# A change to a kernel

A Trainium2 kernel in Tile. Each change is traced through the code before it is run; then its result is given, and at the end why.

## The inputs

From the reference program:

~~~python
D_MODEL = 1024
BATCH = 1
SEQ = 2048
DEPTH = 2
CONV_WIDTH = D_MODEL // 2
CONV_HEADS = 8
CONV_K = 3
POOL_WIDTH = D_MODEL // 2
POOL_WINDOWS = (2, 4, 8, 16)
POOL_GROUPS = len(POOL_WINDOWS)
POOL_GROUP_DIM = POOL_WIDTH // POOL_GROUPS
MIX_WIDTH = CONV_WIDTH + POOL_WIDTH
IN_COLS = 4 * CONV_WIDTH + 2 * POOL_WIDTH
NORM_EPS = 1e-6
kernel_name = "hybrid_shortconv_pool_parallel_adaln"
_drawn_inputs = setup_inputs
def setup_inputs(seed: int = 0) -> dict:
    key = jax.random.key(seed)
    ks = jax.random.split(key, 12)
    f32 = jnp.float32
    x = jax.random.normal(ks[0], (BATCH, SEQ, D_MODEL), f32)
    c = jax.random.normal(ks[1], (BATCH, D_MODEL), f32)
    w_ada = jax.random.normal(ks[2], (DEPTH, D_MODEL, 3 * D_MODEL), f32) * D_MODEL ** -0.5
    b_ada = 0.01 * jax.random.normal(ks[3], (DEPTH, 3 * D_MODEL), f32)
    g_pre = 1.0 + 0.02 * jax.random.normal(ks[4], (DEPTH, D_MODEL), f32)
    w_in = jax.random.normal(ks[5], (DEPTH, D_MODEL, IN_COLS), f32) * D_MODEL ** -0.5
    w_conv = jax.random.normal(ks[6], (DEPTH, CONV_K, CONV_WIDTH), f32) * CONV_K ** -0.5
    w_pool = jax.random.normal(ks[7], (DEPTH, POOL_GROUPS, POOL_GROUP_DIM, POOL_GROUP_DIM), f32) * POOL_GROUP_DIM ** -0.5
    pool_scale = 1.0 + 0.1 * jax.random.normal(ks[8], (DEPTH, POOL_WIDTH), f32)
    w_out = jax.random.normal(ks[9], (DEPTH, MIX_WIDTH, D_MODEL), f32) * MIX_WIDTH ** -0.5
    g_post = 1.0 + 0.02 * jax.random.normal(ks[10], (DEPTH, D_MODEL), f32)
    return {"x": x, "c": c, "w_ada": w_ada, "b_ada": b_ada, "g_pre": g_pre, "w_in": w_in,
            "w_conv": w_conv, "w_pool": w_pool, "pool_scale": pool_scale,
            "w_out": w_out, "g_post": g_post}
def setup_inputs(seed=0):
    import zlib
    import numpy as np
    out = dict(_drawn_inputs(seed))
    spreads = {}
    factors = {'b_ada': 2.823, 'g_post': 3.656}
    for name, (base, spread) in spreads.items():
        noise = np.random.default_rng([zlib.crc32(name.encode()), seed]).standard_normal(out[name].shape)
        drawn = base * np.exp(spread * noise) if base else spread * noise
        out[name] = __import__('jax').numpy.asarray(drawn.astype(out[name].dtype))
    for name, factor in factors.items():
        out[name] = (out[name] * factor).astype(out[name].dtype)
    return out
~~~

## The kernel

This version passes the check below. Parts that the changes do not touch are left out, as marked.

~~~python
from contextlib import ExitStack, contextmanager
import concourse.bass as bass
import concourse.tile as tile
from concourse import mybir
from concourse._compat import with_exitstack
F32 = mybir.dt.float32
F32R = mybir.dt.float32r
AF = mybir.ActivationFunctionType
ALU = mybir.AluOpType
P = 128
D = 1024
T = 2048
DEPTH = 2
KT = D // P
KH = KT // 2
HS = 512
# ... lines 17 to 19 left out
NCG = 4
# ... lines 21 to 26 left out
EXTRA = (2, 6)
@with_exitstack
def trunk(ctx: ExitStack, tc: tile.TileContext, xt, c, wada, vec, rcp, win, wupt, wpool, wout, out):
    nc = tc.nc
    const = ctx.enter_context(tc.tile_pool(name="const", bufs=1))
    slots = ctx.enter_context(tc.tile_pool(name="slots", bufs=1))
    held = {}
    @contextmanager
    def working(t, r, n, w, v):
        with ExitStack() as st:
            for name, bufs in (("t", t), ("r", r), ("l", n), ("w", w), ("v", v)):
                if bufs:
                    held[name] = st.enter_context(tc.tile_pool(name=name + str(t), bufs=bufs, reuse_waits="tile"))
# ... lines 40 to 45 left out
    def half(name, dtype=F32):
        return held["r"].tile([P, HS], dtype, tag="r", name=name)
    def landing(name, dtype=F32):
        return held["l"].tile([P, HS], dtype, tag="l", name=name)
    def slot(i, shape, name, dtype=F32R):
        return slots.tile(shape, dtype, tag=f"q{i}", name=name)
# ... lines 52 to 71 left out
    wu = {
        (l, g): dram.tile([P, KT, P], F32, name=f"wu{l}_{g}") for l in range(DEPTH) for g in range(NCG)
    }
    x1 = [dram.tile([P, KT, TB], F32, name=f"x1_{b}") for b in range(NB)]
    yin = {(l, b): dram.tile([P, KT, TB], F32, name=f"yin{l}_{b}") for l in range(DEPTH) for b in range(NB)}
    late = [dram.tile([P, KH, 3, HS], F32, name=f"late{n}") for n in range(DEPTH * NB)]
    sums = {
        (l, n): dram.tile([P, 2, 4, KH * P], F32R, name=f"sums{l}_{n}") for l in range(DEPTH) for n in range(3 * NCG)
    }
    ysp = {
        (l, b): dram.tile([P, KT, TB], F32, name=f"ysp{l}_{b}") for l in range(DEPTH) for b in range(NB)
# ... lines 83 to 85 left out
    E2, E1 = 0.7, 1.22
    class Work:
        def __init__(self):
# ... lines 89 to 113 stand in the diff
        else:
            e_hi.tensor_copy(hi, src)
        e_lo.tensor_tensor(lo, src, hi.bitcast(F32), op=ALU.subtract)
    class Weights:
# ... lines 118 to 138 stand in the diff
    def load_first(src, dst, raw, defer):
        raw = raw.rearrange("p (a b) -> p a b", b=P)
        nc.sync.dma_start(raw, src)
        parts = [
            lambda n=n: split(raw[:, n * KH : (n + 1) * KH], dst[n][:, 0], dst[n][:, 1], nc.scalar, nc.gpsimd)
            for n in range(2)
        ]
        parts[0]()
        defer.append(parts[1])
# ... lines 148 to 152 left out
    def ada_fin(l, kind, k0, k1):
# ... lines 154 to 156 left out
        nc.vector.tensor_tensor(mod[:, l, s], mod[:, l, s], vecs[:, l, V_ADA + s.start : V_ADA + s.stop], op=ALU.add)
        if kind == 1:
            nc.vector.scalar_tensor_tensor(
                apre[:, l, ks], mod[:, l, s], 1.0, vecs[:, l, V_PRE + k0 : V_PRE + k1], op0=ALU.add, op1=ALU.mult
            )
        elif kind == 2:
            nc.vector.tensor_tensor(gg[:, l, ks], mod[:, l, s], vecs[:, l, V_POST + k0 : V_POST + k1], op=ALU.mult)
    def ada_task(l, j):
        w = []
        def load():
            for n in range(2):
                w.append(landing("adaw"))
                nc.sync.dma_start(w[n], wada[l, j][:, n * HS : (n + 1) * HS])
        def steps():
            for n, m in enumerate((mod, mod2)):
                nc.vector.scalar_tensor_tensor(
# ... lines 173 to 184 stand in the diff
        nc.vector.scalar_tensor_tensor(r, a, 1.5, r, op0=ALU.add, op1=ALU.mult)
    def rsqrt_steps(ps, n, r):
        v = half("rs_v")[:, :n]
        a = half("rs_a")[:, :n]
        nc.scalar.activation(a, ps, AF.Ln, bias=epsc)
        nc.scalar.activation(v, ps, AF.Identity, bias=epsc)
# ... lines 191 to 193 left out
        yield 3 * E2
    def rsqrt_short(ps, n, r, between=None):
        for i, _ in enumerate(rsqrt_steps(ps, n, r)):
            if i == 0 and between is not None:
                between()
        return r
    def mean_split(acc):
        ah, al = half("ah", F32R), half("al", F32R)
        split(acc, ah, al, nc.scalar, nc.vector)
        return ah, al
    def mean_mm(parts):
        ps = aux("ps_stat")
        for i in range(2):
            nc.tensor.matmul(ps, lhsT=ones, rhs=parts[i], start=i == 0, stop=i == 1)
        return ps
    def add_square(accs, s, src):
        if s not in accs:
            accs[s] = half("acc")
            nc.scalar.activation(accs[s], src, AF.Square)
            return 0
        q = half("sq")
        nc.scalar.activation(q, src, AF.Square)
        nc.vector.tensor_tensor(accs[s], accs[s], q, op=ALU.add)
        return E2
# ... lines 218 to 227 left out
    xstat = {}
    ry = {}
    def x_stat_task(b, s, k, accs, later):
        t = []
        def load():
# ... lines 233 to 245 stand in the diff
        nc.scalar.activation(hi, u, AF.Identity, bias=mod[:, l, k : k + 1])
    def prenorm_lo(hi, lo, l, k, u):
        nc.vector.scalar_tensor_tensor(lo, u, mod[:, l, k : k + 1], hi.bitcast(F32), op0=ALU.add, op1=ALU.subtract)
    PASSES = ((0, 0), (0, 1), (1, 0))
    def mm_k(ws, ps, rhs, k, first, last, passes=PASSES, end=(1, 0)):
        for wi, ri in passes:
            for s in range(len(ps)):
                nc.tensor.matmul(
                    ps[s],
                    lhsT=ws[k // KH][:, wi, k % KH, :],
                    rhs=rhs(k, ri, s),
                    start=first and (wi, ri) == PASSES[0],
# ... lines 258 to 263 left out
    def mix_task(l, g, n, later):
        raw = []
        def load():
            raw.append(landing("wupt"))
            nc.sync.dma_start(raw[0].rearrange("p (a b) -> p a b", b=P), wupt[l, g][:, n * KH : (n + 1) * KH])
        def steps():
            ps = aux("ps_wu")
            for k in range(KH):
                o = slice(k * P, (k + 1) * P)
                nc.tensor.matmul(ps[:, o], lhsT=raw[0][:, o], rhs=wp[l][:, g, :], start=True, stop=True)
            def keep():
                t = half("wk")
                nc.scalar.copy(t, ps)
# ... lines 277 to 283 stand in the diff
    def w_src(l, kind, i, half=None):
        w = wu[l, i] if kind == "up" else win[l, COL[kind] + i]
        return w if half is None else w[:, half * KH : (half + 1) * KH]
    def sum_task(l, n, u):
        kind, i = PAIRS[n]
# ... lines 289 to 291 left out
        def load():
            for h in (0, 1):
                rs.append(pair(landing(f"raw{h}", F32R)))
                for row in (1, 0):
                    src = w_src(l, PAIR_OF[kind][row], i)[:, h * KH + 2 * u : h * KH + 2 * u + 2]
                    nc.sync.dma_start(rs[h][:, 1 - row].bitcast(F32).rearrange("p (a b) -> p a b", b=P), src)
        def steps():
            r0, r1 = [t.bitcast(F32) for t in rs]
            x, xh = pair(half("s13", F32R)), pair(half("s13h", F32R))
            xf = x.bitcast(F32)
            tt = nc.vector.tensor_tensor
            a21, a11, a22, a12 = r0[:, 0], r0[:, 1], r1[:, 0], r1[:, 1]
            tt(xf[:, 0], a21, a22, op=ALU.add)
# ... lines 305 to 314 stand in the diff
            dst = sums[l, n]
            nc.gpsimd.dma_start(dst[:, 0, 0:4:2, cols].bitcast(F32), xh.bitcast(F32))
            nc.gpsimd.dma_start(dst[:, 1, 0:4:2, cols].bitcast(F32), xf)
# ... lines 318 to 324 stand in the diff
    IN_ORDER = [(kind, i) for i in range(NCG) for kind in ("ua", "up", "ca", "gp", "ba", "ga")]
    def windows(l, b, g, u):
        nc.vector.tensor_copy(hu[l][:, g, :], u[:, TB : TB + HALO])
        cur, w = u, 1
        while w < WINDOWS[g]:
            nxt = tmp("win")
            lo = 2 * w - 1
            nc.vector.tensor_tensor(nxt[:, lo:], cur[:, lo:], cur[:, lo - w : HALO + TB - w], op=ALU.add)
# ... lines 333 to 335 left out
        if b == 0:
            e = half("edge")[:, :HALO]
            nc.vector.tensor_tensor(e, cur[:, HALO : 2 * HALO], rc[:, g, :], op=ALU.mult)
        nc.vector.scalar_tensor_tensor(pd, pd, 1.0 / w, u[:, HALO:], op0=ALU.mult, op1=ALU.subtract)
# ... lines 340 to 353 left out
    class Later:
        def __init__(self):
            self.now, self.q = 0, []
        def __call__(self, n, f):
            self.q.append((self.now + n, f))
# ... lines 359 to 364 left out
        def flush(self):
            while self.q:
                self.tick()
    def in_phase(l, b, hrhs, tasks, later, started, yplaces, wplaces):
        y = [[None] * NH for _ in range(KT)]
        us, usb, zt, ct = {}, {}, {}, {}
        halves = lambda o, n: range(o, o + n, HS)
# ... lines 372 to 378 stand in the diff
            nc.vector.tensor_copy(u[:, :HALO], hu[l][:, g, :])
            for h, ps in zip(halves(o, n), pss):
                nc.scalar.copy(u[:, HALO + h : HALO + h + HS], ps)
            yield 0.2
            us[g] = yield from windows(l, b, g, u)
        def use_gp(g, o, n, pss):
            m = us[g]
# ... lines 386 to 392 stand in the diff
        def use_ua(i, o, n, pss):
            if o == 0:
# ... lines 395 to 401 stand in the diff
                ct[i] = tmp("cv")
                nc.vector.tensor_copy(zt[i][:, :2], hz[l][:, i, :])
            z = zt[i]
            for h, ps in zip(halves(o, n), pss):
                nc.vector.tensor_tensor(z[:, 2 + h : 2 + h + HS], ps, usb[i][:, h : h + HS], op=ALU.mult)
                yield E2
            if o + n == TB:
                nc.vector.tensor_copy(hz[l][:, i, :], z[:, TB : TB + 2])
            yield from conv(l, i, ct[i][:, o : o + n], z, o, n)
        def use_ba(i, o, n, pss):
            for h, ps in zip(halves(o, n), pss):
                t = ct[i][:, h : h + HS]
                nc.vector.tensor_tensor(t, ps, t, op=ALU.mult)
                yield E2
        def use_ga(i, o, n, pss):
            t = ct[i][:, o : o + n]
# ... lines 418 to 424 stand in the diff
        use = {"up": use_up, "gp": use_gp, "ua": use_ua, "ca": use_ca, "ba": use_ba, "ga": use_ga}
        order = START_ORDER
        pss, wss = started
# ... lines 428 to 434 stand in the diff
            kind, i = order[n]
            for _ in use[kind](i, 0, HS, [pss[n]]):
                pass
        for part in (range(0, 3), range(3, first)):
            ps1 = {n: bank("ps_in") for n in part} if part[0] == 0 else {}
            for n, k in [(n, k) for k in range(KT) for n in part] if ps1 else [(n, k) for n in part for k in range(KT)]:
                if n not in ps1:
# ... lines 442 to 448 stand in the diff
                if part[0]:
                    later.tick()
                    work.run(0.6)
                if k == KT - 1:
                    kind, i = order[n]
                    work.q.append(use[kind](i, HS, HS, [ps1[n]]))
# ... lines 455 to 465 stand in the diff
            m = 2 * (n - first)
            for k in range(KT):
# ... lines 468 to 480 stand in the diff
        later.flush()
        return lambda k: y[k]
    PRODUCTS = (
        ("A11", "B11"), ("S2", "T2"), ("S3", "T3"), ("S1", "T1"), ("A12", "B21"), ("A22", "T4"), ("S4", "B22"),
    )
    EARLY = ("B11", "T2", "T3", "T1")
# ... lines 487 to 499 stand in the diff
                n, (a, _) = m // 7, PRODUCTS[m % 7]
                kind, i = PAIRS[n]
                if a in SUM:
                    ops[m] = slot(ring[m % len(ring)], [P, 2, KH, P], "ws")
                    nc.gpsimd.dma_start(ops[m].rearrange("p a b c -> p a (b c)"), sums[l, n][:, :, SUM[a]])
                else:
                    row, part = QUARTER[a]
                    raws[m] = held["w"].tile([P, HS], F32, tag="w", name="raw")
                    nc.sync.dma_start(
# ... lines 509 to 522 stand in the diff
        def put_y(k, t):
            if k == NCG - 1:
# ... lines 525 to 529 left out
        mult, add = ALU.mult, ALU.add
        tt = nc.vector.tensor_tensor
        def after_a(i, z, second, v, d):
            tt(second[:, hi], v, second[:, hi], op=mult)
            nc.vector.tensor_copy(hz[l][:, i, :], z[:, TB : TB + 2])
            ct[i] = tmp("cv")[:, :TB]
            yield E2 + 0.1
            yield from conv(l, i, ct[i], z, 0, TB)
        def after_b(i, t, second, v):
            tt(t[:, hi], v, t[:, hi], op=mult)
            yield E2
            tt(t, t, second, op=mult)
            put_y(i, t)
            yield E1
        def after_p(i, u, second):
            pd = yield from windows(l, b, i, u)
# ... lines 546 to 553 stand in the diff
        for f in fills[:4]:
# ... lines 555 to 561 stand in the diff
                z = tmp("z")
                nc.vector.tensor_copy(z[:, :2], hz[l][:, i, :])
# ... lines 564 to 570 left out
            for p, (_, hn) in enumerate(PRODUCTS):
                m = 7 * n + p
                load(m + 1 + LOAD)
                ps = bank("ps_in") if p < 4 else (a, c, d)[p - 4]
                for k in range(KH):
                    for wi, ri in PASSES:
                        nc.tensor.matmul(
                            ps, lhsT=ops[m][:, wi, k, :], rhs=h[hn][k][:, ri, :],
                            start=p < 4 and k == 0 and (wi, ri) == (0, 0), stop=k == KH - 1 and (wi, ri) == (1, 0),
                            skip_group_check=p > 3,
                        )
                later.tick()
                free = 2.5
                if n == 0:
                    if p in (0, 1):
                        for f in fills[4 + 4 * p : 8 + 4 * p]:
                            f[1]()
                            free -= E2
# ... lines 589 to 602 stand in the diff
                    c = ps
                    tt(second[:, hi], c, v, op=add)
                    free -= E2
                elif p == 3:
                    d = ps
                    tt(second[:, hi], d, second[:, hi], op=add)
                    free -= E2
                elif p == 4 and kind == "P":
                    nc.scalar.copy(u[:, HALO : HALO + HS], a)
                elif p == 5:
                    tt(second[:, lo], c, v, op=add)
                    free -= E2
                    if kind == "A":
                        tt(second[:, lo], a, second[:, lo], op=mult)
                        free -= E2
                    else:
                        nc.scalar.activation(second, second, AF.Silu)
                    if kind == "B":
                        mix.drain()
                        t = ct[i]
                        tt(t[:, lo], a, t[:, lo], op=mult)
                        free -= E2
                elif p == 6:
                    if kind == "P":
                        tt(u[:, HALO + HS :], d, v, op=add)
                        mix.q.append(after_p(i, u, second))
                    else:
                        tt(v, d, v, op=add)
# ... lines 631 to 638 stand in the diff
        return kept
    OUT_ORDER = [0, 4, 1, 5, 2, 6, 7, 3]
    def log_exp():
        nc.scalar.preload_act_table_set("natural_log_exp_and_others")
    def y_fills(l, b, yplaces):
        y = [[None] * NH for _ in range(KT)]
        raws = {}
        def load(k, s):
            raws[k, s] = landing("yraw")
            nc.sync.dma_start(raws[k, s], yin[l, b][:, k, s * HS : (s + 1) * HS])
        def settle(k, s, kept):
            t = y[k][s] = slot(yplaces[k][s], [P, 2, HS], "y")
            src = kept[k][:, s * HS : (s + 1) * HS] if k in kept else raws.pop((k, s))
            split(src, t[:, 0], t[:, 1], nc.scalar, nc.vector)
        return y, load, settle
    def out_phase(l, b, y, nl, nb, ws, hplaces, lplaces):
        log_exp()
        h = {name: [None] * KH for name in EARLY + LATE}
        hp = iter(hplaces)
        spill = late[l * NB + b]
        tt = nc.vector.tensor_tensor
        accs = {}
# ... lines 661 to 663 left out
        def settle(t, raw):
            split(raw, t[:, 0], t[:, 1], nc.scalar, nc.vector)
        def operands(k):
            xs = []
            def load():
                for kk in (k, k + KH):
                    xs.append(tmp("xin")[:, :TB])
                    nc.sync.dma_start(xs[-1], x_src(nl, kk, nb * TB, TB))
            def steps():
                a, c = xs
                sh = lambda kk: mod[:, nl, kk : kk + 1]
                for t, kk in ((c, k + KH), (a, k)):
                    nc.vector.scalar_tensor_tensor(t, t, apre[:, nl, kk : kk + 1], rn, op0=ALU.mult, op1=ALU.mult)
                    yield E1
                b11, t1, t3, t2 = [place(k, name, hp) for name in ("B11", "T1", "T3", "T2")]
                r1, r3, r2 = [half(n) for n in ("r1", "r3", "r2")]
                nc.scalar.activation(c, c, AF.Identity, bias=sh(k + KH))
# ... lines 681 to 739 stand in the diff
            def load():
                spare[name, k] = landing("late")
                nc.sync.dma_start(spare[name, k], spill[:, k, n])
            def fin():
                t = h[name][k] = slot(p, [P, 2, HS], "h")
                settle(t, spare.pop((name, k)))
            return load, fin
        fills = [fill(n, name, k) for n, name in enumerate(LATE) for k in range(KH)]
        st = {}
        def opening(p):
            if p == 0:
                for _ in evict(KT - 1, ps):
                    pass
            if p == 1:
                st["parts"] = [mean_split(accs.pop(s)) for s in range(NH)]
            if p == 3:
                st["mean"] = [mean_mm(parts) for parts in st["parts"]]
                for s in range(NH):
                    ry[l, b, s] = rsqrt_short(st["mean"][s], HS, half("ry"))
        return h, fills, opening
    def finish_tasks(l, b, later):
        accs = {}
        def task(s, k):
            e = []
            def load():
                e.extend([landing("fin"), landing("fin")])
                nc.sync.dma_start(e[0], ysp[l, b][:, k, s * HS : (s + 1) * HS])
# ... lines 767 to 774 stand in the diff
                nc.gpsimd.dma_start(x1[b][:, k, s * HS : (s + 1) * HS], e[1])
                first = s not in accs
# ... lines 777 to 790 stand in the diff
        log_exp()
        pending = []
        def finish(yg, nt, o, xs, r):
            for q in range(4):
# ... lines 795 to 797 left out
                nc.vector.tensor_tensor(t, t, g, op=ALU.add)
# ... lines 799 to 801 left out
        for part, (po, n) in enumerate(((0, HS), (HS, HS // 2), (HS + HS // 2, HS // 2))):
            o = n0 + po
            if part == 0:
                yg = [wide("yg", n) for _ in range(4)]
            else:
                yg = [half("yg").rearrange("p (a b) -> p a b", b=n) for _ in range(4)]
            acc = half("yacc")[:, :n]
            xs = []
            pst = aux("ps_stat")[:, :n]
# ... lines 811 to 816 stand in the diff
                        ws.settle(2 * j + i // KH + 3)
                    mm_k(
                        [ws.ws[2 * j], ws.ws[2 * j + 1]], [ps],
                        lambda k, ri, s: y[k][po // HS][:, ri, po % HS : po % HS + n], k, i == 0, i == KT - 1,
                    )
                    if part == 2 and j == KT - 1 and i == 5:
                        nc.tensor.matmul(pst, lhsT=onesf, rhs=acc, start=True, stop=False)
                if j == 0 and pending:
                    pending.pop()()
                if part == 0 and j == 3:
                    for q in range(4):
                        xs.append(slot(spare[q], [P, 2, n], "xl", F32) if q < 3 else wide("xl", n))
                        nc.sync.dma_start(xs[q], x_pair(l, q, o, n))
                if part == 2 and j == KT - 1:
                    sq = half("sq")[:, :n]
                    nc.scalar.activation(sq, ps, AF.Square)
# ... lines 833 to 835 left out
                else:
                    sq = half("sq")[:, :n]
# ... lines 838 to 855 left out
    def start(l):
# ... lines 857 to 905 left out
        def load_group(n):
# ... lines 907 to 910 left out
            raw = slot((18, 19, 26, 27)[n - 2], [P, D], "raw", F32) if 2 <= n < 6 else tmp("raw")[:, :D]
# ... lines 912 to 950 left out
        for n in range(KT):
# ... lines 952 to 979 left out
            if n == KT - 2:
                parts = half("ah", F32R), half("al", F32R)
# ... lines 982 to 1002 left out
    def out_weights(l, places, raw=None):
        return Weights([wout[l, j][:, n * KH : (n + 1) * KH] for j in range(KT) for n in range(2)], places, raw)
    with working(9, 4, 4, 3, 0):
        with tc.manual_schedule(engines={E.DVE, E.PE, E.Activation}):
            hrhs, started = start(0)
        with tc.manual_schedule():
            later = Later()
            tasks = [mix_task(0, g, n, later) for g in range(1, NCG) for n in range(2)]
            tasks += [ada_task(0, 2 * KT + k) for k in range(KT)]
            tasks += [call_task(lambda: ada_fin(0, 2, 0, KT), 0.3)]
            tasks += [sum_task(0, n, u) for n, u in units]
            tasks += [call_task(lambda: load_wpool(1), 0.1)]
            tasks += [sum_task(1, n, u) for n, u in mine("AB")[: 2 * EXTRA[0]]]
            tasks += [mix_task(1, g, n, later) for g in range(NCG) for n in range(2)]
            accs = {}
            tasks += [x_stat_task(1, s, k, accs, later) for s in range(NH) for k in range(KT)]
            y0 = in_phase(0, 0, hrhs, tasks, later, started, yplaces, wplaces)
# ... lines 1020 to 1025 stand in the diff
            h, fills, opening = out_phase(*blocks[n - 1], y, l, b, ws, hplaces, lplaces)
            ring = wplaces[:2] + yorder[:4] + wplaces[2:3]
            hp = {}
            it = iter(hplaces)
            for k in range(KH):
                for name in ("B11", "T1", "T3", "T2"):
                    hp[name, k] = next(it)
            it = iter(lplaces)
            for name in LATE:
                for k in range(KH):
                    hp[name, k] = next(it)
            later = Later()
            tasks = finish_tasks(*blocks[n - 1], later)
# ... lines 1039 to 1044 left out
            if (l, b) == (1, 0):
                tasks = [sum_task(1, n_, u) for n_, u in sorted(rest)[2 * EXTRA[1] :]] + tasks
# ... lines 1047 to 1049 left out
            old = ring
            after = [old[(nu + m) % len(old)] for m in range(len(old))]
            places = [hp[name, k] for name in EARLY for k in range(KH)]
            late_places = [hp[name, k] for name in LATE for k in range(KH)]
            d = dict(zip(PLACED, places))
# ... lines 1055 to 1057 left out
            if last:
                ws = out_weights(l, after + late_places[:9], lambda: landing("raw"))
            else:
                ws = out_weights(l, after[:3])
            inner = [(k, m) for k, m in PLACED if k != NCG - 1]
            def close(p):
                def f(kept):
                    if p == 0:
                        for q in inner[:4]:
                            y_load(*q)
                        ws.load(2)
                        return 0
                    for q in inner[4 * p - 4 : 4 * p]:
                        y_settle(*q, kept)
                    for q in inner[4 * p : 4 * p + 4]:
                        y_load(*q)
                    return 2.8 + (ws.settle(p - 2) if p > 2 else 0)
                return f
            closing = {p: close(p) for p in range(5)}
            kept = in_seven(l, b, h, fills, opening, tasks, later, old, closing)
# ... lines 1078 to 1082 left out
            if last:
                out_last(l, b, y, ws, late_places[9:])
def kernel(**inputs):
# ... lines 1086 to 1114 left out
    args = [nc.dram_tensor(k, v.shape, F32, kind="ExternalInput").ap() for k, v in arrays.items()]
    args.append(nc.dram_tensor("yt", (D, T), F32, kind="ExternalOutput").ap())
# ... lines 1117 to 1120 left out
~~~

## The check

Each version is built for the chip and then run in the instruction-level simulator with its race detector on. The run must end, and the outputs must be finite and agree with the reference within bounds. A version can fail by a data race, a semaphore race, a deadlock, NaN or inf, wrong values, a read of memory that it has not written, or a refusal by the build. The simulator fills memory that was never written with NaN and refuses most reads of bytes that still belong to an earlier tile. Tile gives a tile its slot at its first write; tiles of one tag take their slots in the order in which the code first writes them, while other ready work may be reordered; a deadlock over slots is found when the kernel is built.

## Change 1, to the kernel above

~~~diff
--- before.py
+++ after.py
@@ -89,25 +89,53 @@
             self.q = []
         def run(self, us):
             while us > 0 and self.q:
-                c = next(self.q[0], None)
+                try:
+                    c = next(self.q[0])
+                except StopIteration:
+                    self.q.pop(0)
+                    continue
                 if c is None:
-                    self.q.pop(0)
-                else:
-                    us -= c
+                    break
+                us -= c
             return us
         def drain(self):
-            self.run(1e9)
-    def queue(tasks, lead):
-        tasks = list(tasks)
-        loaded = 0
-        for i, (_, steps) in enumerate(tasks):
-            while loaded < min(len(tasks), i + lead + 1):
-                tasks[loaded][0]()
-                loaded += 1
-            if i == 0:
-                yield 0.1
-                yield 0.1
-            yield from steps()
+            while self.q:
+                self.run(1e9)
+    class Paced:
+        def __init__(self, tasks, lead, turns):
+            self.tasks, self.lead, self.turns = list(tasks), lead, turns
+            self.left = sum(t[2] for t in self.tasks)
+            self.loaded = self.at = 0
+            self.gen = None
+            self.credit = 0.0
+        def prime(self, at):
+            while self.loaded < min(len(self.tasks), at + self.lead + 1):
+                self.tasks[self.loaded][0]()
+                self.loaded += 1
+        def run(self, free=1e9):
+            self.credit = min(self.credit + self.left / max(1, self.turns), 4.0)
+            self.turns -= 1
+            if self.turns <= 0:
+                self.credit = 1e9
+            while self.at < len(self.tasks) and self.credit > 0 and free > 0:
+                if self.gen is None:
+                    self.prime(self.at)
+                    self.gen = self.tasks[self.at][1]()
+                try:
+                    c = next(self.gen)
+                except StopIteration:
+                    self.gen = None
+                    self.at += 1
+                    continue
+                if c is None:
+                    break
+                self.credit -= c
+                self.left -= c
+                free -= c
+        def drain(self):
+            self.turns = 0
+            while self.at < len(self.tasks):
+                self.run()
     def split(src, hi, lo, e_hi, e_lo):
         if e_hi is nc.scalar:
             nc.scalar.copy(hi, src)
@@ -118,21 +146,27 @@
         def __init__(self, src, places, raw=None):
             self.src, self.places, self.raws, self.ws = src, places, {}, {}
             self.raw = raw or (lambda: held["w"].tile([P, HS], F32, tag="w", name="raw"))
-            self.loaded = self.settled = 0
+            self.loaded = self.highs = self.settled = 0
         def load(self, upto):
             while self.loaded < min(upto, len(self.src)):
                 m = self.loaded
                 self.raws[m] = self.raw()
                 nc.sync.dma_start(self.raws[m].rearrange("p (a b) -> p a b", b=P), self.src[m])
                 self.loaded += 1
+        def high(self, upto):
+            self.load(upto)
+            while self.highs < min(upto, len(self.src)):
+                m = self.highs
+                self.ws[m] = slot(self.places[m % len(self.places)], [P, 2, KH, P], "ws")
+                nc.scalar.copy(self.ws[m][:, 0], self.raws[m].rearrange("p (a b) -> p a b", b=P))
+                self.highs += 1
         def settle(self, upto):
             us = 0
-            self.load(upto)
+            self.high(upto)
             while self.settled < min(upto, len(self.src)):
                 m = self.settled
-                t = slot(self.places[m % len(self.places)], [P, 2, KH, P], "ws")
-                split(self.raws.pop(m).rearrange("p (a b) -> p a b", b=P), t[:, 0], t[:, 1], nc.scalar, nc.vector)
-                self.ws[m] = t
+                t, raw = self.ws[m], self.raws.pop(m).rearrange("p (a b) -> p a b", b=P)
+                nc.vector.tensor_tensor(t[:, 1], raw, t[:, 0].bitcast(F32), op=ALU.subtract)
                 self.settled += 1
                 us += E2
             return us
@@ -173,12 +207,12 @@
                     w[n], w[n], 1.0, cb[:, n * HS : (n + 1) * HS], op0=ALU.mult, op1=ALU.mult, accum_out=m[:, l, j : j + 1]
                 )
                 yield E2
-        return load, steps
+        return load, steps, 2 * E2
     def call_task(f, us):
         def steps():
             f()
             yield us
-        return lambda: None, steps
+        return (lambda: None), steps, us
     def newton(r, v, a):
         nc.vector.scalar_tensor_tensor(a, v, -0.5, r, op0=ALU.mult, op1=ALU.mult)
         nc.vector.tensor_tensor(a, a, r, op=ALU.mult)
@@ -233,13 +267,24 @@
             t.append(landing("xin"))
             nc.sync.dma_start(t[0], x_src(0, k, b * TB + s * HS, HS))
         def steps():
-            yield add_square(accs, s, t[0])
+            first = s not in accs
+            if first:
+                accs[s] = half("acc")
+            q = accs[s] if first else half("sq")
+            nc.scalar.activation(q, t[0], AF.Square)
+            yield None
+            if not first:
+                nc.vector.tensor_tensor(accs[s], accs[s], q, op=ALU.add)
+                yield E2
             if k == KT - 1:
                 yield from stat_steps(accs.pop(s), (0, b, s), later)
-        return load, steps
+        return load, steps, E2 * ((k > 0) + (k == KT - 1))
     def stat_steps(acc, key, later):
-        parts = mean_split(acc)
-        later(3, lambda: xstat.update({key: mean_mm(parts)}))
+        ah, al = half("ah", F32R), half("al", F32R)
+        nc.scalar.copy(ah, acc)
+        yield None
+        nc.vector.tensor_tensor(al, acc, ah.bitcast(F32), op=ALU.subtract)
+        later(3, lambda: xstat.update({key: mean_mm((ah, al))}))
         yield E2
     def prenorm_hi(hi, l, k, u, r):
         nc.vector.scalar_tensor_tensor(u, u, apre[:, l, k : k + 1], r, op0=ALU.mult, op1=ALU.mult)
@@ -277,7 +322,7 @@
                 nc.gpsimd.dma_start(wu[l, g][:, n * KH : (n + 1) * KH], t.rearrange("p (a b) -> p a b", b=P))
             later(1, keep)
             yield 0.3
-        return load, steps
+        return load, steps, 0.3
     PAIRS = [(kind, i) for i in range(NCG) for kind in ("P", "A", "B")]
     COL = {"ua": UA, "ba": BA, "ca": CA, "ga": GA, "up": UP, "gp": GP}
     PAIR_OF = {"A": ("ua", "ca"), "P": ("up", "gp"), "B": ("ba", "ga")}
@@ -305,10 +350,12 @@
             tt(xf[:, 1], a11, a21, op=ALU.subtract)
             tt(r0[:, 1], xf[:, 0], a11, op=ALU.subtract)
             tt(r1[:, 1], a12, r0[:, 1], op=ALU.subtract)
+            yield 4 * 0.4
+            yield None
             nc.scalar.copy(xh, xf)
             for t in rs:
                 nc.scalar.copy(t[:, 0], t.bitcast(F32)[:, 1])
-            yield 4 * 0.4
+            yield None
             tt(x, xf, xh.bitcast(F32), op=ALU.subtract)
             for t in rs:
                 tt(t[:, 1], t.bitcast(F32)[:, 1], t.bitcast(F32)[:, 0], op=ALU.subtract)
@@ -318,7 +365,7 @@
             for m in range(2):
                 nc.gpsimd.dma_start(dst[:, :, 1 + 2 * m, cols].bitcast(F32), rs[m].bitcast(F32))
             yield E2 + 0.8
-        return load, steps
+        return load, steps, E2 + 2.4
     START_ORDER = [("ua", 0), ("ua", 1)] + [(kind, i) for i in range(2) for kind in ("ca", "ba", "ga")]
     START_ORDER += [(kind, i) for i in range(2) for kind in ("up", "gp")]
     START_ORDER += [(kind, i) for i in range(2, NCG) for kind in ("ua", "up", "ca", "gp", "ba", "ga")]
@@ -372,7 +419,11 @@
         def put_y(k, t, o, n):
             for h in halves(o, n):
                 d = y[k][h // HS] = slot(yplaces[k][h // HS], [P, 2, HS], "y")
-                split(t[:, h - o : h - o + HS], d[:, 0], d[:, 1], nc.scalar, nc.vector)
+                nc.scalar.copy(d[:, 0], t[:, h - o : h - o + HS])
+            yield None
+            for h in halves(o, n):
+                d = y[k][h // HS]
+                nc.vector.tensor_tensor(d[:, 1], t[:, h - o : h - o + HS], d[:, 0].bitcast(F32), op=ALU.subtract)
                 yield E2
         def use_up(g, o, n, pss):
             u = tmp("u")
@@ -386,7 +437,7 @@
             sg = tmp("sgp")[:, :TB]
             for h, ps in zip(halves(o, n), pss):
                 nc.scalar.activation(sg[:, h : h + HS], ps, AF.Silu)
-            yield 0.1
+            yield None
             pool_gate(l, g, m, sg)
             yield E1
             yield from put_y(NCG + g, m, 0, TB)
@@ -395,7 +446,7 @@
                 usb[i] = tmp("ua")
             for h, ps in zip(halves(o, n), pss):
                 nc.scalar.copy(usb[i][:, h : h + HS], ps)
-            yield 0.1
+            yield None
         def use_ca(i, o, n, pss):
             if o == 0:
                 zt[i] = tmp("z")
@@ -418,7 +469,7 @@
             sg = tmp("sga")[:, :n]
             for h, ps in zip(halves(o, n), pss):
                 nc.scalar.activation(sg[:, h - o : h - o + HS], ps, AF.Silu)
-            yield 0.1
+            yield None
             nc.vector.tensor_tensor(t, t, sg, op=ALU.mult)
             yield E1 * n / TB
             yield from put_y(i, t, o, n)
@@ -428,7 +479,7 @@
         first = len(wss)
         work = Work()
         mixes = [mix_task(l, 0, n, later) for n in range(2)]
-        for load, _ in mixes:
+        for load, _, _ in mixes:
             load()
         ws = Weights([w_src(l, *order[n], h) for n in range(first, len(order)) for h in range(2)], wplaces)
         for n in range(first):
@@ -442,7 +493,7 @@
                     ps1[n] = bank("ps_in")
                     work.run(5)
                 if n == 4 and k == 0:
-                    for _, steps in mixes:
+                    for _, steps, _ in mixes:
                         for _ in steps():
                             pass
                 mm_k(wss[n], [ps1[n]], lambda k, ri, s_: hrhs(k, ri, 1), k, k == 0, k == KT - 1)
@@ -455,11 +506,15 @@
                 if n == 4 and k == KT - 1:
                     ws.load(2)
                 if n == 5 and k == KT - 1:
-                    ws.settle(1)
-        work.drain()
-        ws.settle(2)
-        bg = Work()
-        bg.q.append(queue(tasks, 1))
+                    ws.high(1)
+                    ws.load(3)
+                if n == 6:
+                    if k == 3:
+                        ws.settle(1)
+                        ws.high(2)
+                    if k == KT - 1:
+                        ws.settle(2)
+        bg = Paced(tasks, 1, 7 * (len(order) - first) - 4)
         for n in range(first, len(order)):
             kind, i = order[n]
             ps = [bank("ps_in") for _ in range(NH)]
@@ -468,13 +523,15 @@
                 mm_k([ws.ws[m], ws.ws[m + 1]], ps, hrhs, k, k == 0, k == KT - 1)
                 later.tick()
                 free = 1.25
-                if k == 0:
-                    ws.load(m + 4)
-                if k in (3, 5):
-                    free -= ws.settle(m + 3 + k // 5)
+                hh = m + k // KH
+                if k % KH == 0:
+                    ws.high(hh + 3)
+                    ws.load(hh + 5)
+                if k % KH == 1:
+                    free -= ws.settle(hh + 3)
                 free = work.run(free)
-                if k != 7:
-                    bg.run(free)
+                if free > 0:
+                    bg.run(free + 1)
             work.q.append(use[kind](i, 0, TB, ps))
         work.drain()
         bg.drain()
@@ -487,13 +544,13 @@
     LATE = ("B21", "T4", "B22")
     QUARTER = {"A11": (0, 0), "A12": (0, 1), "A22": (1, 1)}
     SUM = {"S1": 0, "S2": 1, "S3": 2, "S4": 3}
-    LOAD, SETTLE = 6, 3
+    LOAD, HIGH, SETTLE = 6, 2, 1
     def in_seven(l, b, h, fills, opening, tasks, later, ring, closing):
         ops, raws = {}, {}
         kept = {}
         ct = {}
         nm = 7 * len(PAIRS)
-        pos = {"load": 0, "settle": 0}
+        pos = {"load": 0, "high": 0, "settle": 0}
         def load(upto):
             while pos["load"] < min(upto, nm):
                 m = pos["load"]
@@ -509,14 +566,22 @@
                         raws[m].rearrange("p (a b) -> p a b", b=P), w_src(l, PAIR_OF[kind][row], i, part)
                     )
                 pos["load"] += 1
+        def high(upto):
+            load(upto)
+            while pos["high"] < min(upto, nm):
+                m = pos["high"]
+                if m in raws:
+                    ops[m] = slot(ring[m % len(ring)], [P, 2, KH, P], "ws")
+                    nc.scalar.copy(ops[m][:, 0], raws[m].rearrange("p (a b) -> p a b", b=P))
+                pos["high"] += 1
         def settle(upto):
             us = 0
-            load(upto)
+            high(upto)
             while pos["settle"] < min(upto, nm):
                 m = pos["settle"]
                 if m in raws:
-                    ops[m] = slot(ring[m % len(ring)], [P, 2, KH, P], "ws")
-                    split(raws.pop(m).rearrange("p (a b) -> p a b", b=P), ops[m][:, 0], ops[m][:, 1], nc.scalar, nc.vector)
+                    raw = raws.pop(m).rearrange("p (a b) -> p a b", b=P)
+                    nc.vector.tensor_tensor(ops[m][:, 1], raw, ops[m][:, 0].bitcast(F32), op=ALU.subtract)
                     us += E2
                 pos["settle"] += 1
             return us
@@ -546,8 +611,9 @@
             pool_gate(l, i, pd, second)
             put_y(NCG + i, pd)
             yield E1
-        mix, bg = Work(), Work()
+        mix = Work()
         load(LOAD)
+        high(HIGH)
         settle(SETTLE)
         for f in fills[:4]:
             f[0]()
@@ -555,7 +621,7 @@
             f[1]()
         for f in fills[4:8]:
             f[0]()
-        bg.q.append(queue(tasks, 2))
+        bg = Paced(tasks, 2, nm - 4 - 9)
         for n, (kind, i) in enumerate(PAIRS):
             final = n == len(PAIRS) - 1
             if kind == "A":
@@ -589,14 +655,17 @@
                         for f in fills[8 + 4 * p : 12 + 4 * p]:
                             f[0]()
                     opening(p)
+                    if p == 2:
+                        bg.prime(0)
                 if final and p in closing:
                     free -= closing[p](kept)
                 free -= settle(m + 1 + SETTLE)
+                high(m + 1 + HIGH)
                 if p == 0:
                     a = ps
-                elif p == 1:
                     v = held["v"].tile([P, HS], F32, tag="v", name="v")
                     nc.scalar.copy(v, a)
+                elif p == 1:
                     tt(v, ps, v, op=add)
                     free -= E2
                 elif p == 2:
@@ -631,8 +700,8 @@
                         mix.q.append(after_a(i, z, second, v, d) if kind == "A" else after_b(i, t, second, v))
                     free -= E2
                 free = mix.run(free)
-                if free > 0 and (n or p > 3) and n < len(PAIRS) - 1:
-                    bg.run(free)
+                if (n or p > 3) and n < len(PAIRS) - 1:
+                    bg.run(max(free, 0.1))
         mix.drain()
         bg.drain()
         later.flush()
@@ -681,59 +750,72 @@
                 nc.scalar.activation(b11[:, 0], a[:, :HS], AF.Identity, bias=sh(k))
                 tt(r1, a[:, HS:], a[:, :HS], op=ALU.subtract)
                 yield E2
+                yield None
                 nc.scalar.copy(t1[:, 0], r1)
                 tt(r2, c[:, HS:], r1, op=ALU.subtract)
                 yield E2
-                nc.scalar.copy(t2[:, 0], r2)
                 nc.vector.scalar_tensor_tensor(r3, c[:, HS:], sh(k), a[:, HS:], op0=ALU.subtract, op1=ALU.subtract)
                 yield E2
+                yield None
+                nc.scalar.copy(t2[:, 0], r2)
                 nc.scalar.copy(t3[:, 0], r3)
                 nc.vector.scalar_tensor_tensor(
                     b11[:, 1], a[:, :HS], sh(k), b11[:, 0].bitcast(F32), op0=ALU.add, op1=ALU.subtract
                 )
+                yield E2
+                tt(t1[:, 1], r1, t1[:, 0].bitcast(F32), op=ALU.subtract)
                 yield E2
                 tt(a[:, :HS], c[:, :HS], r2, op=ALU.subtract)
                 yield E2
                 nc.gpsimd.dma_start(spill[:, k, 0], c[:, :HS])
                 nc.gpsimd.dma_start(spill[:, k, 1], a[:, :HS])
                 nc.gpsimd.dma_start(spill[:, k, 2], c[:, HS:])
-                for t, raw in ((t1, r1), (t2, r2), (t3, r3)):
+                for t, raw in ((t2, r2), (t3, r3)):
                     tt(t[:, 1], raw, t[:, 0].bitcast(F32), op=ALU.subtract)
                     yield E2
-            return load, steps
+            return load, steps, 0
         def evict(j, ps):
-            us = 0
             for s in range(NH):
                 t = half("yg")
                 nc.scalar.activation(t, ps[s], AF.Copy, scale=gg[:, l, j : j + 1])
                 nc.gpsimd.dma_start(ysp[l, b][:, j, s * HS : (s + 1) * HS], t)
-                us += add_square(accs, s, ps[s])
-                yield us
+                first = s not in accs
+                if first:
+                    accs[s] = half("acc")
+                q = accs[s] if first else half("sq")
+                nc.scalar.activation(q, ps[s], AF.Square)
+                yield None
+                if not first:
+                    tt(accs[s], accs[s], q, op=ALU.add)
+                    yield E2
         def norm():
             for s in range(NH):
                 yield from rsqrt_steps(xstat.pop((nl, nb, s)), HS, rn[:, s * HS : (s + 1) * HS])
         rn = tmp("rn")[:, :TB]
-        work, bg = Work(), Work()
+        work = Work()
         work.q.append(norm())
-        bg.q.append(queue([operands(k) for k in range(KH)], 1))
+        ops = [operands(k) for k in range(KH)]
+        ops[0][0]()
+        nl_ = 0
         for j in range(KT):
             ps = [bank("ps_out") for _ in range(NH)]
             for n, k in enumerate(range(KT) if j else OUT_ORDER):
-                if n % KH == 0 and j:
-                    ws.load(2 * j + n // KH + 3)
+                hh = 2 * j + n // KH
                 mm_k([ws.ws[2 * j], ws.ws[2 * j + 1]], ps, lambda k, ri, s: y[k][s][:, ri], k, n == 0, n == KT - 1)
                 free = 1.25
+                if n % KH == 0:
+                    ws.high(hh + 3)
+                    ws.load(hh + 5)
                 if n % KH == 1:
-                    free -= ws.settle(2 * j + n // KH + 3)
-                free = work.run(free)
-                if free > 0 and (j or n > 5):
-                    bg.run(free)
-                if n % KH == 0 and not j:
-                    ws.load(2 * j + n // KH + 4)
+                    free -= ws.settle(hh + 3)
+                if n == 6 and j < KH:
+                    work.q.append(ops[j][1]())
+                    if j + 1 < KH:
+                        ops[j + 1][0]()
+                work.run(free)
             if j < KT - 1:
-                work.q.append(evict(j, ps))
+                work.q.insert(0, evict(j, ps))
         work.drain()
-        bg.drain()
         spare = {}
         def fill(n, name, k, it=iter(lplaces)):
             p = next(it)
@@ -767,8 +849,9 @@
                 nc.sync.dma_start(e[1], x_src(l, k, b * TB + s * HS, HS))
             def steps():
                 nc.vector.tensor_tensor(e[0], e[0], ry[l, b, s], op=ALU.mult)
+                yield E2
                 nc.vector.tensor_tensor(e[1], e[1], e[0], op=ALU.add)
-                yield 2 * E2
+                yield E2
                 if l + 1 == DEPTH:
                     nc.gpsimd.dma_start(out_dst(k, b * TB + s * HS, HS), e[1])
                     return
@@ -777,14 +860,15 @@
                 if first:
                     accs[s] = half("xacc")
                 q = accs[s] if first else e[0]
+                yield None
                 nc.scalar.activation(q, e[1], AF.Square)
-                yield 0.1
+                yield None
                 if not first:
                     nc.vector.tensor_tensor(accs[s], accs[s], q, op=ALU.add)
                     yield E2
                 if k == KT - 1:
                     yield from stat_steps(accs.pop(s), (l + 1, b, s), later)
-            return load, steps
+            return load, steps, E2 * (2 + (l + 1 < DEPTH) * ((k > 0) + (k == KT - 1)))
         return [task(s, k) for s in range(NH) for k in range(KT)]
     def out_last(l, b, y, ws, spare):
         n0 = b * TB
@@ -811,6 +895,7 @@
             for j in range(KT):
                 if part == 0 and j:
                     ws.load(2 * j + 6)
+                    ws.high(2 * j + 3)
                 ps = bank("ps_out")[:, :n]
                 for i, k in enumerate(OUT_ORDER if part or j == 0 else range(KT)):
                     if part == 0 and i % KH == 1:
@@ -1020,6 +1105,7 @@
             y = [y0(k) for k in range(KT)]
     with working(5, 8, 6, 3, 2), tc.manual_schedule():
         ws = out_weights(0, wplaces)
+        ws.load(3)
         ws.settle(2)
         for n, (l, b) in enumerate(blocks[1:], 1):
             lplaces = yorder[4:]
~~~

### Trace

1. Hunks in order.
- `Work.run`: `None` now ends a turn. `queue` becomes `Paced`, with credit, `prime` and `drain`.
- `Weights`: `high` (ScalarE copy into a `ws` slot) is split from `settle` (VectorE subtract). Tags `w` and `q{i}`.
- `ada_task`, `call_task`, `mix_task`, `sum_task`, `x_stat_task`, `operands`, finish tasks: a third tuple element, plus `yield None` between ScalarE and VectorE work. Tag `r`.
- `put_y`, `use_*`: copies first, subtracts after a `None`.
- `in_phase`: `ws.high(1)`, `ws.load(3)`, `ws.settle`, `ws.high` around n=5 and 6; `high(hh+3)`, `load(hh+5)`, `settle(hh+3)` after.
- `in_seven`: `LOAD, HIGH, SETTLE = 6, 2, 1` (was `LOAD, SETTLE = 6, 3`); `v` is written at p=0; tag `v`.
- `out_phase`: same weight schedule, `operands` queued at n=6, `evict` put at the front.
- `out_last`: `ws.high(2*j+3)`. Main: `ws.load(3)`.

2. `Work` and `Paced`. Does any generator get lost? `None` breaks out with the generator kept in `self.q[0]` or `self.gen`, and both `drain` methods loop until the list is empty. `Paced.drain` sets `turns = 0`, so each `run` gets credit 1e9. All callers unpack three elements (`for load, _, _ in mixes`, `for _, steps, _ in mixes`); the mix steps run to the end there. `in_phase` still runs `for _ in use[kind](...)`, which ignores the yielded value. This closes.

3. `Weights` in `in_phase`, tag `w` with 3 buffers. At hh, `settle(hh+2)` has been done by the trip before. `load(hh+5)` leaves raws hh+2, hh+3, hh+4 live: three tiles in three slots. First trip: `load(3)` after `high(1)` gives raws 0, 1, 2; `settle(1)` at n=6, k=3 and `settle(2)` at k=7 free 0 and 1 before `load(5)`. In a middle block with m=10: k=0 writes ws 12, k=4 writes ws 13, and even on a three-place ring ws 13 shares with ws 10, whose last reader is k=3. The list `wplaces` and the slots of `wss` are in left-out lines, so the `high(2)` at n=6 stays untested. Nothing printed fails.

4. `out_phase`. At j=0 `OUT_ORDER` ends with k=3 at n=7, which reads `ws.ws[0]`. `high(4)` at n=4 writes ws 3, which on `after[:3]` takes the slot of ws 0. ScalarE then waits for the matmul at n=7. Does PE before n=7 need a later ScalarE instruction? Its operands are ws 0 and 1 and `y`, all prepared before, so PE proceeds and the wait ends. Raw count is again three. This closes.

5. `v` in `in_seven`. It is now first written at p=0 by `nc.scalar.copy(v, a)`, from the bank the p=0 matmuls filled; p=1 reads it in `tt(v, ps, v, op=add)`. The bank `a` is accumulated again at p=4, after that copy. With two buffers, the A tile at n=1 must be released before n=3; `mix.drain()` in B at p=5 runs `after_a` before that. Written before read, and closed.

6. Tag `w` in `in_seven`, middle trip. `load(m + 1 + LOAD)` reaches index m+6. `settle(m + 1 + SETTLE)` now reaches index m+1 at trip m, so at the load of trip m indices m+1..m+6 are unsettled. Raw products are p = 0, 4, 5 (`A11`, `A12`, `A22`); six consecutive indices hold at most three of them. Three slots in `working(5, 8, 6, 3, 2)` suffice while nothing else uses tag `w`.

7. Does anything else use it? In the last pair (n=11, m=77..83), `close(0)` runs at p=0 and does `y_load` for `inner[:4]`, then `ws.load(2)`. For a non-last block `ws = out_weights(l, after[:3])` has no raw argument, so these two raws come from `held["w"]`. At m=77 the raw of index 77 was settled at m=76. Indices 81 (p=4) and 82 (p=5) were loaded at m=75 and 76 and are not settled. Live: raw 81, raw 82, then ws raw 0 takes the third slot. ws raw 1 is the fourth tile: its `nc.sync.dma_start` must wait until one of these three is released.

8. When is raw 81 released? Its last reader is the subtract in `settle`, at the trip with m+1 = 81, so m=80, p=3. Its ScalarE copy comes from `high(m + 1 + HIGH)` at m=79, at the end of p=2, after `closing[2]`. With `SETTLE` 3 that subtract stood at m=78, p=1.

9. What stands behind the waiting DMA? At p=1 `close(1)` settles `inner[0:4]`, whose loads precede `ws.load(2)` on the sync queue, and then calls `y_load` for `inner[4:8]`. The `load` in `y_fills` issues `nc.sync.dma_start(raws[k, s], ...)`, on the same sync queue behind ws raw 1. The Trainium skill's DMA page states that a DMA's semaphore wait happens on the issuing sequencer before dispatch, so under `tc.manual_schedule()` these loads are not issued until ws raw 1 is.

10. At p=2 `close(2)` calls `y_settle` for `inner[4:8]`: a ScalarE copy of the `yraw` tile, then a VectorE subtract. Both wait for the loads of step 9. The skill's PSUM page calls the ScalarE and VectorE queues strict FIFO, so the copy for raw 81 (end of p=2) and its subtract (p=3) stand behind them. The ring is: ws raw 1 DMA waits for the subtract of ws raw 0 (`ws.settle(1)` in `close(3)`), raw 81 or raw 82; each of these waits behind `y_settle` of `inner[4:8]`; that waits for `y_load` of p=1; that waits behind the ws raw 1 DMA. Can `kept` spare it? `settle` skips the raw only for k in `kept`; `inner` drops k = 3, and `range(5)` closings of four entries say `inner[4:8]` exists. The assignment of `y_load` is in left-out lines 1055-1057, but its name and arguments match `y_fills`. The ring does not open.

11. Before the change the same four tiles met, but raw 81's subtract at p=1 came before p=2's `y_settle`, so the ring was absent. The smaller `SETTLE` creates it.

12. Remaining: `out_last` has `load(2j+6)` over settled 2j+2, four landing tiles of six; closes. In `in_phase`, `sq` held over a `None` adds one live `r` tile of four; a fifth would need an `edge` beside `ah`, `al`, `acc` and `sq`, possible only on exact pacing.

13. The ring of steps 7 to 10 follows from program order alone, on the first non-last pass through `in_seven`. It is a wait for a tile's slot, so the build should find it. Expected: a deadlock over tag `w`.

Verdict before the run: it deadlocks (chance of passing: 8 in 100).

### Result

The version deadlocked.

~~~text
DeadlockException: Deadlock detected!
Tile yraw_5520 (needed by I-5521, InstDMACopy from kernel.py::717) is waiting for a slot of tag 'l' of pool 'l5' (bufs=6); all of that tag's slots are held by raw0_5387, raw0_5398, raw0_5492, raw1_5390, raw1_5401, raw1_5495.
If the tiles on a line above must be live at the same time, raise bufs= for their tag or give some of them another tag.
  line 1203, in kernel: with tile.TileContext(nc) as tc:
~~~

## Trying a fix

The first `yraw` of `close(0)` waits for tag `l`. Its six slots hold three `raw0`/`raw1` pairs, so three `sum_task` loads. `Paced(tasks, 2, nm - 4 - 9)` keeps three tasks loaded, but `bg.run` is skipped in the last pair. Even at credit 1e9 a run stops at `None` or when `free` is spent, so the pacing guarantees no finish by then. `bg.drain()` stands after the loop, behind the closings that need those slots. Draining before the first closing supplies the deadline and keeps the pacing. The ring over `w` of steps 7 to 10 is separate and would come next: raws 81 and 82 plus two weight raws are four tiles in three slots. `close(0)` may load only one; `ws.settle(2)` at p=4 loads the other.

~~~diff
--- before.py
+++ after.py
@@ -659,4 +659,5 @@
                         bg.prime(0)
                 if final and p in closing:
+                    bg.drain()
                     free -= closing[p](kept)
                 free -= settle(m + 1 + SETTLE)
@@ -1152,5 +1153,5 @@
                         for q in inner[:4]:
                             y_load(*q)
-                        ws.load(2)
+                        ws.load(1)
                         return 0
                     for q in inner[4 * p - 4 : 4 * p]:
~~~

After the drain no background task is left to hold tag `l`, so four `yraw` tiles fit its six slots. With `ws.load(1)` tag `w` holds raws 81, 82 and one weight raw; raw 81 is subtracted at p=3, before the second weight raw is wanted. The drain emits several tasks in one burst, whose `half` tiles must fit tag `r` beside those of unfinished `mix` work. Left-out lines and later blocks, which this build never reached, are the larger risk. Chance of passing: 69 in 100.

The patched version passed the check.

The run confirms that the build no longer finds a deadlock; the patched version was not run on a chip. The patch cures the fault and keeps pacing, `high` and `settle`. It gives up loading the second weight raw early. "would come next" is not shown: no run tested either hunk alone, so `ws.load(1)` rests on the count. The later `bg.drain()` now finds nothing left. No other printed place shows the slip.

## Why change 1 failed

The rule comes from the code and the message: a tile waits for a slot of its tag, and under `tc.manual_schedule()` the steps that free the slot must not stand behind the waiter. Here the leftover `steps` stood behind `y_settle`, which waits for the `yraw` loads.

Turns are 84 - 13 = 71, and `bg.run` is called 3 + 70 = 73 times, so credit is unlimited only in the last three calls. A `sum_task` has two `None`s and so spans at least three calls, a boundary call being shared with its neighbour. Three unfinished tasks fit this; the exact pacing was not recounted.

The old `queue` had no credit limit and no `None` that ended a turn, and used all of `free`. That it finished before the last pair is likely.

The ring over `w`, which no run shows, would break the same rule: with `SETTLE` 1 a raw stays live two trips longer, and the subtract that frees the slot for the second weight raw stands behind steps that wait for loads queued after it. A closing may ask for more weight raws than there are free slots only where the freeing step does not stand behind such a wait. Before the change the earlier subtract opened it.

On a chip. The build stops while the instructions are being ordered, so no program exists and nothing reaches a chip.

The trace in hindsight. The outcome was reached by a wrong cause. Step 13, "a deadlock over tag `w`", misses the one that the build reported, over tag `l` of pool `l5`. Step 2's "This closes" is too wide for `Paced`: no generator is lost, as it says, but it did not ask where the drain stands, and the drain came after `y_load`.

The count of steps 7 to 9 holds, but no run shows the ring: `y_load` precedes `ws.load(2)`, so `l` comes first, and the patched version takes out both at once. Step 10 rested on left-out lines for `y_load`. Step 12's fifth `r` tile is a guess.

To carry over. When background work is paced instead of run as fast as free time allows, check that its leftover steps do not stand behind work that waits for a later load, where that load needs one of the slots that their loaded tiles hold. Count the tiles held by the lead against `bufs`, and find where the drain stands.
